# Per-head mean-square matmuls of the second block's producer, split into 64×64 array tiles, with the matching PSUM reads on the Vector engine

A Trainium2 kernel in raw Bass, reviewed for correctness before it was run.

## The reference

~~~python
import math
import jax, jax.numpy as jnp
from jax import lax
import numpy as np
D_MODEL = 1024
BATCH = 1
SEQ = 512
DEPTH = 2
POOL_WIDTH = D_MODEL // 4
FOURIER_WIDTH = D_MODEL // 4
ATTN_WIDTH = D_MODEL // 2
POOL_WINDOWS = (2, 4, 8, 16)
N_POOL_GROUPS = len(POOL_WINDOWS)
POOL_GROUP_DIM = POOL_WIDTH // N_POOL_GROUPS
N_FOURIER_GROUPS = 4
FOURIER_GROUP_DIM = FOURIER_WIDTH // N_FOURIER_GROUPS
ATTN_HEADS = 4
ATTN_HEAD_DIM = ATTN_WIDTH // (2 * ATTN_HEADS)
ATTN_V_DIM = 2 * ATTN_HEAD_DIM
Q_BLOCK = 128
D_FF = 2816
IN_COLS = POOL_WIDTH + FOURIER_WIDTH + 3 * ATTN_WIDTH
NORM_EPS = 1e-6
def alibi_slopes(n_heads):
    return jnp.array([2.0 ** (-8.0 * (i + 1) / n_heads) for i in range(n_heads)], dtype=jnp.float32)
def lambda_init_fn(layer_idx):
    return 0.8 - 0.6 * math.exp(-0.3 * layer_idx)
def rmsnorm(x, g):
    xf = x.astype(jnp.float32)
    y = xf * lax.rsqrt(jnp.mean(xf * xf, axis=-1, keepdims=True) + NORM_EPS)
    return (y * g.astype(jnp.float32)).astype(x.dtype)
def swiglu(x, w_gate, w_up, w_down):
    return (jax.nn.silu(x @ w_gate) * (x @ w_up)) @ w_down
def pool_mixer(a, pool_w, pool_scale):
    B, S, _ = a.shape
    af = a.reshape(B, S, N_POOL_GROUPS, POOL_GROUP_DIM).astype(jnp.float32)
    prefix = jnp.concatenate(
        [jnp.zeros((B, 1, N_POOL_GROUPS, POOL_GROUP_DIM), jnp.float32), jnp.cumsum(af, axis=1)], axis=1)
    t = jnp.arange(S)
    outs = []
    for g, w in enumerate(POOL_WINDOWS):
        left = w // 2
        right = w - 1 - left
        hi = jnp.minimum(t + right + 1, S)
        lo = jnp.maximum(t - left, 0)
        pg = prefix[:, :, g]
        win_sum = jnp.take(pg, hi, axis=1) - jnp.take(pg, lo, axis=1)
        cnt = (hi - lo).astype(jnp.float32)[None, :, None]
        outs.append(win_sum / cnt - af[:, :, g])
    m = jnp.stack(outs, axis=2).astype(a.dtype)
    y = jnp.einsum('bsgc,gcd->bsgd', m, pool_w).reshape(B, S, POOL_WIDTH)
    return y * pool_scale
def fourier_mixer(f, fourier_w):
    B, S, _ = f.shape
    f4 = f.reshape(B, S, N_FOURIER_GROUPS, FOURIER_GROUP_DIM).astype(jnp.float32)
    y = jnp.real(jnp.fft.fft2(f4, axes=(1, 3), norm='ortho'))
    y = y.astype(f.dtype).reshape(B, S, FOURIER_WIDTH)
    return y @ fourier_w
def diff_attention(q, k, v, lam, lam_init, head_norm):
    B, S = q.shape[0], q.shape[1]
    n_blk = S // Q_BLOCK
    scale = ATTN_HEAD_DIM ** -0.5
    slopes = alibi_slopes(ATTN_HEADS)
    kpos = jnp.arange(S, dtype=jnp.float32)
    qb = q.reshape(B, n_blk, Q_BLOCK, ATTN_HEADS, 2, ATTN_HEAD_DIM).transpose(1, 0, 2, 3, 4, 5)
    def one_block(args):
        q_blk, i = args
        qpos = (i * Q_BLOCK + jnp.arange(Q_BLOCK)).astype(jnp.float32)
        bias = -slopes[:, None, None] * jnp.abs(qpos[:, None] - kpos[None, :])
        s = jnp.einsum('bqhjd,bkhjd->bhjqk', q_blk, k).astype(jnp.float32) * scale + bias[None, :, None]
        p = jax.nn.softmax(s, axis=-1)
        attn = p[:, :, 0] - lam.astype(jnp.float32) * p[:, :, 1]
        return jnp.einsum('bhqk,bkhe->bqhe', attn.astype(v.dtype), v)
    o = lax.map(one_block, (qb, jnp.arange(n_blk)))
    o = o.transpose(1, 0, 2, 3, 4).reshape(B, S, ATTN_HEADS, ATTN_V_DIM)
    o = rmsnorm(o, head_norm.reshape(ATTN_HEADS, ATTN_V_DIM)) * (1.0 - lam_init)
    return o.reshape(B, S, ATTN_WIDTH)
def first_inputs(seed: int = 0) -> dict:
    key = jax.random.key(seed)
    ks = jax.random.split(key, 24)
    f32 = jnp.float32
    def nrm(k, shape, fan_in):
        return jax.random.normal(k, shape, f32) * (fan_in ** -0.5)
    def gain(k, shape):
        return 1.0 + 0.05 * jax.random.normal(k, shape, f32)
    return {
        "x": jax.random.normal(ks[0], (BATCH, SEQ, D_MODEL), f32),
        "ffn1_norm": gain(ks[1], (DEPTH, D_MODEL)),
        "ffn1_w_gate": nrm(ks[2], (DEPTH, D_MODEL, D_FF), D_MODEL),
        "ffn1_w_up": nrm(ks[3], (DEPTH, D_MODEL, D_FF), D_MODEL),
        "ffn1_w_down": nrm(ks[4], (DEPTH, D_FF, D_MODEL), D_FF),
        "mix_norm": gain(ks[5], (DEPTH, D_MODEL)),
        "w_in": nrm(ks[6], (DEPTH, D_MODEL, IN_COLS), D_MODEL),
        "pool_w": nrm(ks[7], (DEPTH, N_POOL_GROUPS, POOL_GROUP_DIM, POOL_GROUP_DIM), POOL_GROUP_DIM),
        "pool_scale": gain(ks[8], (DEPTH, POOL_WIDTH)),
        "fourier_w": nrm(ks[9], (DEPTH, FOURIER_WIDTH, FOURIER_WIDTH), FOURIER_WIDTH),
        "lam_q1": 0.1 * jax.random.normal(ks[10], (DEPTH, ATTN_HEAD_DIM), f32),
        "lam_k1": 0.1 * jax.random.normal(ks[11], (DEPTH, ATTN_HEAD_DIM), f32),
        "lam_q2": 0.1 * jax.random.normal(ks[12], (DEPTH, ATTN_HEAD_DIM), f32),
        "lam_k2": 0.1 * jax.random.normal(ks[13], (DEPTH, ATTN_HEAD_DIM), f32),
        "attn_head_norm": gain(ks[14], (DEPTH, ATTN_WIDTH)),
        "w_out": nrm(ks[15], (DEPTH, D_MODEL, D_MODEL), D_MODEL),
        "ffn2_norm": gain(ks[16], (DEPTH, D_MODEL)),
        "ffn2_w_gate": nrm(ks[17], (DEPTH, D_MODEL, D_FF), D_MODEL),
        "ffn2_w_up": nrm(ks[18], (DEPTH, D_MODEL, D_FF), D_MODEL),
        "ffn2_w_down": nrm(ks[19], (DEPTH, D_FF, D_MODEL), D_FF),
        "final_norm": gain(ks[20], (D_MODEL,)),
    }
def first_block(x, ffn1_norm, ffn1_w_gate, ffn1_w_up, ffn1_w_down, mix_norm, w_in, pool_w, pool_scale,
              fourier_w, lam_q1, lam_k1, lam_q2, lam_k2, attn_head_norm, w_out,
              ffn2_norm, ffn2_w_gate, ffn2_w_up, ffn2_w_down, final_norm):
    B, S, _ = x.shape
    c0 = POOL_WIDTH
    c1 = c0 + FOURIER_WIDTH
    c2 = c1 + ATTN_WIDTH
    c3 = c2 + ATTN_WIDTH
    for l in range(DEPTH):
        h = rmsnorm(x, ffn1_norm[l])
        x = x + 0.5 * swiglu(h, ffn1_w_gate[l], ffn1_w_up[l], ffn1_w_down[l])
        h = rmsnorm(x, mix_norm[l])
        p = h @ w_in[l]
        a = p[..., :c0]
        f = p[..., c0:c1]
        q = p[..., c1:c2].reshape(B, S, ATTN_HEADS, 2, ATTN_HEAD_DIM)
        k = p[..., c2:c3].reshape(B, S, ATTN_HEADS, 2, ATTN_HEAD_DIM)
        v = p[..., c3:].reshape(B, S, ATTN_HEADS, ATTN_V_DIM)
        lam_init = lambda_init_fn(l)
        lam = (jnp.exp(jnp.sum(lam_q1[l].astype(jnp.float32) * lam_k1[l].astype(jnp.float32)))
               - jnp.exp(jnp.sum(lam_q2[l].astype(jnp.float32) * lam_k2[l].astype(jnp.float32)))
               + lam_init)
        y_pool = pool_mixer(a, pool_w[l], pool_scale[l])
        y_four = fourier_mixer(f, fourier_w[l])
        y_attn = diff_attention(q, k, v, lam, lam_init, attn_head_norm[l]).astype(x.dtype)
        y = jnp.concatenate([y_pool, y_four, y_attn], axis=-1) @ w_out[l]
        x = x + y
        h = rmsnorm(x, ffn2_norm[l])
        x = x + 0.5 * swiglu(h, ffn2_w_gate[l], ffn2_w_up[l], ffn2_w_down[l])
    return rmsnorm(x, final_norm)
HEAD_DIM = 64
N_HEADS_MOBA = 6
N_HEADS_DIL = 6
N_HEADS_MEM = 4
D_MOBA = N_HEADS_MOBA * HEAD_DIM
D_DIL = N_HEADS_DIL * HEAD_DIM
D_MEM = N_HEADS_MEM * HEAD_DIM
D_MIX = D_MOBA + D_DIL + D_MEM
D_IN = 4 * D_MOBA + 4 * D_DIL + 2 * D_MEM
N_MEM = 256
MOBA_BLOCK = 256
MOBA_TOPK = 3
MOBA_Q_CHUNK = 32
DIL_PATTERNS = ((128, 1), (512, 4), (2048, 16))
ROPE_THETA = 10000.0
EPS = 1e-6
def rms_norm(x, g):
    xf = x.astype(jnp.float32)
    y = xf * lax.rsqrt(jnp.mean(xf * xf, axis=-1, keepdims=True) + EPS)
    return (y * g.astype(jnp.float32)).astype(x.dtype)
def rope(x):
    T = x.shape[2]
    half = HEAD_DIM // 2
    inv = ROPE_THETA ** (-jnp.arange(half, dtype=jnp.float32) / half)
    ang = jnp.arange(T, dtype=jnp.float32)[:, None] * inv[None, :]
    cos, sin = jnp.cos(ang), jnp.sin(ang)
    x1 = x[..., :half].astype(jnp.float32)
    x2 = x[..., half:].astype(jnp.float32)
    out = jnp.concatenate([x1 * cos - x2 * sin, x2 * cos + x1 * sin], axis=-1)
    return out.astype(x.dtype)
def to_heads(t, n):
    B, T, _ = t.shape
    return t.reshape(B, T, n, HEAD_DIM).transpose(0, 2, 1, 3)
def from_heads(t):
    B, H, T, dh = t.shape
    return t.transpose(0, 2, 1, 3).reshape(B, T, H * dh)
def moba_attention(q, k, v):
    B, H, T, dh = q.shape
    nb = -(-T // MOBA_BLOCK)
    Tp = nb * MOBA_BLOCK
    pad = ((0, 0), (0, 0), (0, Tp - T), (0, 0))
    q, k, v = jnp.pad(q, pad), jnp.pad(k, pad), jnp.pad(v, pad)
    kb = k.reshape(B, H, nb, MOBA_BLOCK, dh)
    vb = v.reshape(B, H, nb, MOBA_BLOCK, dh)
    k_mean = jnp.mean(kb.astype(jnp.float32), axis=3)
    topk = min(MOBA_TOPK, nb - 1)
    n_chunks = Tp // MOBA_Q_CHUNK
    q_chunks = q.reshape(B, H, n_chunks, MOBA_Q_CHUNK, dh).transpose(2, 0, 1, 3, 4)
    b_ix = jnp.arange(B)[:, None, None, None]
    h_ix = jnp.arange(H)[None, :, None, None]
    scale = dh ** -0.5
    def one_chunk(args):
        ci, qc = args
        start = ci * MOBA_Q_CHUNK
        c = start // MOBA_BLOCK
        q_pos = start + jnp.arange(MOBA_Q_CHUNK)
        k_pos = c * MOBA_BLOCK + jnp.arange(MOBA_BLOCK)
        own_k = lax.dynamic_index_in_dim(kb, c, axis=2, keepdims=False)
        own_v = lax.dynamic_index_in_dim(vb, c, axis=2, keepdims=False)
        s_own = jnp.einsum('bhqd,bhkd->bhqk', qc, own_k).astype(jnp.float32) * scale
        s_own = jnp.where(k_pos[None, :] <= q_pos[:, None], s_own, -jnp.inf)
        if topk == 0:
            p = jax.nn.softmax(s_own, axis=-1).astype(vb.dtype)
            return jnp.einsum('bhqk,bhkd->bhqd', p, own_v)
        gate = jnp.einsum('bhqd,bhnd->bhqn', qc.astype(jnp.float32), k_mean)
        gate = jnp.where(jnp.arange(nb) < c, gate, -jnp.inf)
        _, idx = lax.top_k(gate, topk)
        valid = idx < c
        sel_k = kb[b_ix, h_ix, idx]
        sel_v = vb[b_ix, h_ix, idx]
        s_sel = jnp.einsum('bhqd,bhqnkd->bhqnk', qc, sel_k).astype(jnp.float32) * scale
        s_sel = jnp.where(valid[..., None], s_sel, -jnp.inf)
        s_sel = s_sel.reshape(B, H, MOBA_Q_CHUNK, topk * MOBA_BLOCK)
        p = jax.nn.softmax(jnp.concatenate([s_own, s_sel], axis=-1), axis=-1).astype(vb.dtype)
        p_own = p[..., :MOBA_BLOCK]
        p_sel = p[..., MOBA_BLOCK:].reshape(B, H, MOBA_Q_CHUNK, topk, MOBA_BLOCK)
        return (jnp.einsum('bhqk,bhkd->bhqd', p_own, own_v)
                + jnp.einsum('bhqnk,bhqnkd->bhqd', p_sel, sel_v))
    out = lax.map(one_chunk, (jnp.arange(n_chunks, dtype=jnp.int32), q_chunks))
    return out.transpose(1, 2, 0, 3, 4).reshape(B, H, Tp, dh)[:, :, :T]
def dilated_attention(q, k, v):
    B, H, T, dh = q.shape
    scale = dh ** -0.5
    outs, lses = [], []
    for window, dil in DIL_PATTERNS:
        W = window // dil
        n = -(-T // (W * dil))
        L = n * W * dil
        pad = ((0, 0), (0, 0), (0, L - T), (0, 0))
        def split(t):
            return jnp.pad(t, pad).reshape(B, H, n, W, dil, dh).transpose(0, 1, 4, 2, 3, 5)
        qs, ks, vs = split(q), split(k), split(v)
        prev = ((0, 0), (0, 0), (0, 0), (1, 0), (0, 0), (0, 0))
        k_cat = jnp.concatenate([jnp.pad(ks, prev)[:, :, :, :-1], ks], axis=4)
        v_cat = jnp.concatenate([jnp.pad(vs, prev)[:, :, :, :-1], vs], axis=4)
        s = jnp.einsum('bhrnqd,bhrnkd->bhrnqk', qs, k_cat).astype(jnp.float32) * scale
        i = jnp.arange(W)[:, None]
        j = jnp.arange(2 * W)[None, :]
        band = (j >= i) & (j <= i + W)
        first = (jnp.arange(n)[:, None, None] > 0) | (j[None] >= W)
        s = jnp.where(band[None] & first, s, -jnp.inf)
        lse = jax.nn.logsumexp(s, axis=-1)
        p = jnp.exp(s - lse[..., None]).astype(v.dtype)
        o = jnp.einsum('bhrnqk,bhrnkd->bhrnqd', p, v_cat)
        outs.append(o.transpose(0, 1, 3, 4, 2, 5).reshape(B, H, L, dh)[:, :, :T])
        lses.append(lse.transpose(0, 1, 3, 4, 2).reshape(B, H, L)[:, :, :T])
    w = jax.nn.softmax(jnp.stack(lses, axis=0), axis=0)
    o_all = jnp.stack(outs, axis=0).astype(jnp.float32)
    return jnp.einsum('pbht,pbhtd->bhtd', w, o_all).astype(q.dtype)
def memory_attention(q, k, v):
    s = jnp.einsum('bhqd,bhkd->bhqk', q, k).astype(jnp.float32) * (HEAD_DIM ** -0.5)
    p = jax.nn.softmax(s, axis=-1).astype(v.dtype)
    return jnp.einsum('bhqk,bhkd->bhqd', p, v)
def hybrid_layer(x, mem, norm_g, w_in, w_out, mem_norm_g, w_mem_kv, qk_g):
    h = rms_norm(x, norm_g)
    proj = jnp.einsum('btd,de->bte', h, w_in)
    sizes = [D_MOBA] * 4 + [D_DIL] * 4 + [D_MEM] * 2
    cuts = [int(c) for c in np.cumsum(sizes)[:-1]]
    a_q, a_k, a_v, a_g, b_q, b_k, b_v, b_g, m_q, m_g = jnp.split(proj, cuts, axis=-1)
    qa = rope(rms_norm(to_heads(a_q, N_HEADS_MOBA), qk_g[0]))
    ka = rope(rms_norm(to_heads(a_k, N_HEADS_MOBA), qk_g[1]))
    oa = from_heads(moba_attention(qa, ka, to_heads(a_v, N_HEADS_MOBA)))
    qb = rope(rms_norm(to_heads(b_q, N_HEADS_DIL), qk_g[2]))
    kb = rope(rms_norm(to_heads(b_k, N_HEADS_DIL), qk_g[3]))
    ob = from_heads(dilated_attention(qb, kb, to_heads(b_v, N_HEADS_DIL)))
    mkv = jnp.einsum('bmd,de->bme', rms_norm(mem, mem_norm_g), w_mem_kv)
    m_k, m_v = jnp.split(mkv, 2, axis=-1)
    qm = rms_norm(to_heads(m_q, N_HEADS_MEM), qk_g[4])
    km = rms_norm(to_heads(m_k, N_HEADS_MEM), qk_g[5])
    om = from_heads(memory_attention(qm, km, to_heads(m_v, N_HEADS_MEM)))
    y = jnp.concatenate([oa * jax.nn.silu(a_g), ob * jax.nn.silu(b_g), om * jax.nn.silu(m_g)], axis=-1)
    return x + jnp.einsum('bte,ed->btd', y, w_out)
def second_inputs(seed: int = 0) -> dict:
    key = jax.random.key(seed)
    ks = jax.random.split(key, 10)
    f32 = jnp.float32
    x = jax.random.normal(ks[0], (BATCH, SEQ, D_MODEL), f32)
    mem = jax.random.normal(ks[1], (BATCH, N_MEM, D_MODEL), f32)
    norm_g = 1.0 + 0.02 * jax.random.normal(ks[2], (DEPTH, D_MODEL), f32)
    w_in = jax.random.normal(ks[3], (DEPTH, D_MODEL, D_IN), f32) * D_MODEL ** -0.5
    w_out = jax.random.normal(ks[4], (DEPTH, D_MIX, D_MODEL), f32) * (D_MIX ** -0.5) / math.sqrt(2 * DEPTH)
    mem_norm_g = 1.0 + 0.02 * jax.random.normal(ks[5], (DEPTH, D_MODEL), f32)
    w_mem_kv = jax.random.normal(ks[6], (DEPTH, D_MODEL, 2 * D_MEM), f32) * D_MODEL ** -0.5
    qk_g = 1.0 + 0.02 * jax.random.normal(ks[7], (DEPTH, 6, HEAD_DIM), f32)
    return {"x": x, "mem": mem, "norm_g": norm_g, "w_in": w_in, "w_out": w_out,
            "mem_norm_g": mem_norm_g, "w_mem_kv": w_mem_kv, "qk_g": qk_g}
def second_block(x, mem, norm_g, w_in, w_out, mem_norm_g, w_mem_kv, qk_g):
    for layer in range(DEPTH):
        x = hybrid_layer(x, mem, norm_g[layer], w_in[layer], w_out[layer],
                         mem_norm_g[layer], w_mem_kv[layer], qk_g[layer])
    return x
def setup_inputs(seed=0):
    out = dict(first_inputs(seed))
    for name, value in second_inputs(seed + 1).items():
        if name != "x":
            out[name + "_2"] = value
    return out
def reference(
    x, ffn1_norm, ffn1_w_gate, ffn1_w_up, ffn1_w_down, mix_norm, w_in, pool_w, pool_scale,
    fourier_w, lam_q1, lam_k1, lam_q2, lam_k2, attn_head_norm, w_out, ffn2_norm, ffn2_w_gate,
    ffn2_w_up, ffn2_w_down, final_norm, mem_2, norm_g_2, w_in_2, w_out_2, mem_norm_g_2,
    w_mem_kv_2, qk_g_2,
):
    x = first_block(
        x, ffn1_norm, ffn1_w_gate, ffn1_w_up, ffn1_w_down, mix_norm, w_in, pool_w, pool_scale,
        fourier_w, lam_q1, lam_k1, lam_q2, lam_k2, attn_head_norm, w_out, ffn2_norm,
        ffn2_w_gate, ffn2_w_up, ffn2_w_down, final_norm,
    )
    return second_block(
        x, mem_2, norm_g_2, w_in_2, w_out_2, mem_norm_g_2, w_mem_kv_2, qk_g_2,
    )
_drawn_inputs = setup_inputs
def setup_inputs(seed=0):
    import zlib
    import numpy as np
    out = dict(_drawn_inputs(seed))
    spreads = {}
    factors = {'mem_2': 2.718, 'norm_g_2': 8.0, 'mem_norm_g_2': 8.0, 'qk_g_2': 8.0}
    for name, (base, spread) in spreads.items():
        noise = np.random.default_rng([zlib.crc32(name.encode()), seed]).standard_normal(out[name].shape)
        drawn = base * np.exp(spread * noise) if base else spread * noise
        out[name] = __import__('jax').numpy.asarray(drawn.astype(out[name].dtype))
    for name, factor in factors.items():
        out[name] = (out[name] * factor).astype(out[name].dtype)
    return out
~~~

## The kernel before

This version passed the check below.

Parts that the change does not touch are left out, as marked.

~~~python
from contextlib import ExitStack
import math
import numpy as np
import concourse.bass as bass
from concourse import mybir
F32 = mybir.dt.float32
F32R = mybir.dt.float32r
ALU = mybir.AluOpType
ACT = mybir.ActivationFunctionType
AX_X = mybir.AxisListType.X
P = 128
D = 1024
T = 512
KB = D // P
TB = T // P
LAYERS = 2
FF = 2816
FB = FF // P
PANEL = 2048
LO_PARTS = 4
EPS = 1e-6
MASKED = -1e30
UP_PANELS = FB
DOWN_PANELS = FB // 2
FFN_PANELS = UP_PANELS + DOWN_PANELS
MIX_PANELS = 12
OUT_PANELS = 4
LAYER1_PANELS = 2 * FFN_PANELS + MIX_PANELS + OUT_PANELS
GROUPS = 8
LAYER2_PANELS = 2 * GROUPS + OUT_PANELS
BASE2 = LAYERS * LAYER1_PANELS
ALL_PANELS = BASE2 + LAYERS * LAYER2_PANELS
SPARE_PANELS = 2
DOWN_ORDER = [4, 5, 6, 7, 0, 1, 2, 3]
DONE_ORDER = [0, 1, 4, 6, 7, 5, 2, 3]
X_PAIRS = [0, 4, 6, 2]
SUM_BANK = 4
HEADS1 = 4
UNITS1 = HEADS1 * TB
SLOPES = [2.0 ** (-8.0 * (i + 1) / HEADS1) for i in range(HEADS1)]
PAD = 8
WINDOWS = (2, 4, 8, 16)
TOE = 2 * T - P
G_FFN1, G_MIX, G_FFN2, G_POOL, G_HEAD, G_KEEP, G_LAM, NV1 = 0, 8, 16, 24, 26, 30, 31, 32
G_NORM, G_MEM, G_QK, NV2 = 0, 8, 16, 32
C_ID, C_MEAN, C_HALF, C_HEAD, C_EPS = range(5)
NC = 5 * P + 1
MIX_ORDER = (
# ... lines 49 to 59 left out
MIX_UNITS = [(kind, c, i % 4 if i < BEFORE1 else 2 + c, ends) for i, (kind, c, ends) in enumerate(MIX_ORDER)]
FILL_STEPS = {5: 20, 7: 21, 8: 22, 9: 23, 10: 24, 11: 25}
NORM_STEPS = {UNITS1 + 1: 0, UNITS1 + 2: 1, UNITS1 + 4: 2, UNITS1 + 7: 3}
WHOLE = ("q", "k", "v")
NORMED = ("a", "f")
NU = len(MIX_UNITS)
NORMED_BEFORE = [sum(u[0] in NORMED for u in MIX_UNITS[:i]) for i in range(NU + 1)]
SPLIT_BEFORE = [sum(u[0] not in WHOLE for u in MIX_UNITS[:i]) for i in range(NU + 1)]
READY_BEFORE = [sum(u[3] is None for u in MIX_UNITS[:i]) for i in range(NU + 1)]
READY1 = READY_BEFORE[NU]
STEPS = 8
MEM_UNITS = 2 * TB
GROUP_PAIRS = GROUPS - 2
# ... lines 73 to 85 left out
LAG_ATT = 1
LAG_TR = 2
LAG_OUT = 3
LAG_Y = 4
Y_ORDER = [6, 7, 0, 1, 2, 3, 4, 5]
# ... lines 91 to 147 left out
def build(nc, x, mem, stream, vecs1, vecs2, final_g, lamv, consts, dist, masks, recip, rope, out):
    ctx = ExitStack()
    with ctx:
        def sb(name, shape, dt=F32, stack=ctx):
            return stack.enter_context(nc.sbuf_tensor(name, shape, dt))
        def sem(name):
            return ctx.enter_context(nc.semaphore(name))
# ... lines 155 to 181 left out
        eps = cst[:, NC - 1:NC]
        def const(i):
            return cst[:, i * P:(i + 1) * P]
        ffn = ExitStack()
# ... lines 186 to 234 left out
        ps = ctx.enter_context(nc.psum_tensor("ps", [P, 8, 512], F32))
# ... lines 236 to 353 left out
        def _(pe):
# ... lines 355 to 362 left out
            def first_panel(n, p, s):
# ... lines 364 to 374 left out
                pe.wait_ge(square_sum, n + 1)
                pe.matmul(ps[:, SUM_BANK, :], const(C_MEAN), sq[:, 0, :], start=True, stop=True).then_inc(mean_ready, 1)
            def up(p, c, s):
                panel(p)
# ... lines 379 to 383 left out
                mm.then_inc(panel_done, 1)
            def down(p, d, s, F, first=False, last=False):
                panel(p)
                w = [t[:, s, :].rearrange("p (f n) -> p f n", f=2) for t in (w_hi, w_lo)]
# ... lines 388 to 397 left out
            def feed_forward(n, F, p0, odd):
# ... lines 399 to 404 left out
                if n == 0:
                    two_up(1)
                    pe.wait_ge(mem_sq, 2)
                    pe.matmul(ps[:, 5, 0:256], const(C_MEAN), mem_sqs[:, 0, 0:256],
                              start=True, stop=True).then_inc(mem_sum, 1)
                with pe.Fori(2 if n == 0 else 1, FB // 2) as i:
                    two_up(i)
# ... lines 412 to 435 left out
            def mixer1(l, n, p0):
# ... lines 437 to 541 left out
                for s in range(UNITS1 + 6):
                    if s < UNITS1:
# ... lines 544 to 546 left out
                        for j in range(2):
                            r, c = slice(64 * j, 64 * j + 64), slice(P * b, P * b + P)
                            mm = pe.matmul(ps[:, j, :], q_sb[r, h, c], k_sb[r, h, :], start=True, stop=True)
                        mm.then_inc(s_scores, 1)
                    if 3 <= s <= UNITS1 + 2:
# ... lines 552 to 555 left out
                        for kb in range(TB):
                            mm = pe.transpose(ps[:, 4 + u % 2, P * kb:P * kb + P],
                                              att1[:, u % 2, P * kb:P * kb + P], const(C_ID))
                        mm.then_inc(s_tr, 1)
                    if s >= 5 and (s - 5) % 2 == 1 and s - 5 < UNITS1:
# ... lines 561 to 570 left out
                    if s >= 6 and (s - 6) % TB == TB - 1 and s - 6 < UNITS1:
                        h = (s - 6) // TB
                        if h:
                            pe.wait_ge(s_oraw, (HEADS1 - 1) * l + h)
                        pe.matmul(ps[:, 7 - h % 2, :], const(C_EPS), dg[:, h, :], start=True, stop=False)
                        pe.wait_ge(s_osq, HEADS1 * l + h + 1)
                        pe.matmul(ps[:, 7 - h % 2, :], const(C_HEAD), sq[:, 0, :],
                                  start=False, stop=True).then_inc(s_osum, 1)
                    fill(s)
                project_out(p0 + MIX_PANELS, 1, lambda k: pe.wait_ge(s_y, HEADS1 * l + k - 3),
# ... lines 581 to 591 left out
            def head_mean(G, j, width):
                pe.wait_ge(hn_in, 2 * G + j + 1)
                pe.matmul(ps[:, 5 + 2 * j, 0:width], const(C_HALF), sq[:, j, 0:width],
                          start=True, stop=True).then_inc(hn_mm, 1)
            def scores(stage, u):
                b, w = u % TB, slice(0, stage.widths[u])
                c = slice(P * b, P * b + P)
                for h in range(2):
# ... lines 600 to 602 left out
                    else:
                        q, k = qk[r, 0, c], qk[r, 1, w]
                    mm = pe.matmul(ps[:, h, w], q, k, start=True, stop=True)
                return mm
            def outputs(stage, u):
# ... lines 608 to 617 left out
            def attention_step(here, before, s, produce):
# ... lines 619 to 636 left out
                    outputs(stage, u).then_inc(t_o, 1)
                unit = lagged(here, before, s, LAG_TR)
                if unit:
                    stage, u = unit
                    pe.wait_ge(t_att, stage.u0 + u + 1)
                    if not stage.memory:
                        pe.wait_ge(t_thi, stage.u0 + u)
                    elif u >= 2:
                        pe.wait_ge(t_thi, stage.u0 + u - 1)
                    for h in range(2):
                        for kb in range(stage.widths[u] // P):
                            if stage.memory:
                                n = 256 * h + P * kb
                                dst, src = ps[:, 2 + u % 2, n:n + P], att2[:, h, 256 * (u % 2) + P * kb:256 * (u % 2) + P * kb + P]
                            else:
                                dst, src = ps[:, 2 + h, P * kb:P * kb + P], att2[:, h, P * kb:P * kb + P]
                            mm = pe.transpose(dst, src, const(C_ID))
                    mm.then_inc(t_tr, 1)
                if produce:
                    produce(s)
                if here and not here.memory and s == 3:
                    pe.wait_ge(v_in, 7 * here.l + here.gi)
                    pe.wait_ge(t_y, GROUPS * here.l + here.gi)
                    for tb in range(TB):
                        mm = pe.transpose(ps[:, 5, P * tb:P * tb + P],
                                          hraw[:, 0, P * tb:P * tb + P], const(C_ID))
                    mm.then_inc(v_tr, 1)
            def pieces(p, c, bank, ks):
                w = chunk_slices(p % 2)
                for k in ks:
                    if c == 0 and k % 2 == 0:
                        part(p, k // 2)
                    mm = three(ps[:, bank, :], w[0][:, k, c, :], w[1][:, k, c, :],
                               h_hi[:, k, :], h_lo[:, k, :], k == 0, k == KB - 1)
                if KB - 1 in ks:
                    mm.then_inc(panel_done if c else chunk_ready, 1)
            def producer(l, gi):
                base = BASE2 + LAYER2_PANELS * l
                G = GROUPS * l + gi + 1
                p_gv = base + 2 * (gi + 1) + 1
                p_qk = base + 2 * (gi + 2)
                more = gi + 2 < GROUPS
                halves = [range(KB // 2), range(KB // 2, KB)]
                quarters = [range(KB // 4 * i, KB // 4 * (i + 1)) for i in range(4)]
                def mean(j):
                    pe.matmul(ps[:, 7, :], const(C_HALF), sq[:, j, :], start=True, stop=True).then_inc(hn_mm, 1)
                def step(s):
                    if gi == 1 and s == 0:
                        pieces(p_gv - 1, 1, 4, range(KB))
                    if s == 0 and not more:
                        pe.wait_ge(xs_ready, 12 * l + 2 * (gi - 1) + 1)
                    if s == 2:
                        pe.wait_ge(hn_in, 2 * G + 2)
                    if not more:
                        pieces(p_gv, s // 4, (6, 4)[s // 4], quarters[s % 4])
                    elif s < 4:
                        pieces(p_gv, s // 2, (7, 4)[s // 2], halves[s % 2])
                    else:
                        if s == 6:
                            pe.wait_ge(v_in, 7 * l + gi + 1)
                        pieces(p_qk, s // 2 - 2, (6, 4)[s // 2 - 2], halves[s % 2])
                    if s == 2:
                        if more:
                            pe.wait_ge(gate_raw, 7 * l + gi + 1)
                        mean(0)
                    if s == 3:
                        pe.wait_ge(hn_ms, 2 * G + 1)
                        mean(1)
                return step
            def stack2(l):
                n = 3 * LAYERS + l
                p0 = BASE2 + LAYER2_PANELS * l
                g0 = GROUPS * l
                pe.wait_ge(memh_ready, 8 * (l + 1))
                for c in range(4):
                    pe.wait_ge(x_ready, 8 * n + DONE_ORDER.index(c) + 1)
                    mem_chunk(c, p0, mh_hi, mh_lo, 256)
                for j in range(2):
                    head_mean(g0, j, 256)
                pe.wait_ge(h_ready, 8 * n + KB)
                mem_chunk(0, p0 + 2, h_hi, h_lo, T)
                pe.wait_ge(square_sum, n + 1)
                mm = pe.matmul(ps[:, 6, :], const(C_MEAN), y[:, 0, :], start=True, stop=True)
                if l == 0:
                    mm = pe.matmul(ps[:, 4, :], const(C_MEAN), prob2[:, 1, :], start=True, stop=True)
                mm.then_inc(mean_ready, 1)
                mem_chunk(1, p0 + 2, h_hi, h_lo, T)
                pe.wait_ge(hn_ms, 2 * g0 + 2)
                head_mean(g0 + 1, 0, T)
                pe.wait_ge(v_in, 7 * l + 1)
                mem_chunk(2, p0 + 2, h_hi, h_lo, T)
                head_mean(g0 + 1, 1, T)
                pe.wait_ge(scale_in, l + 1)
                for c in range(2):
                    for tb in range(2):
                        mm = pe.transpose(ps[:, 4, 256 * tb + P * c:256 * tb + P * c + P],
                                          hraw[:, c, P * tb:P * tb + P], const(C_ID))
                mm.then_inc(v_tr, 1)
                mem_chunk(3, p0 + 2, h_hi, h_lo, T)
# ... lines 736 to 760 left out
            pe.matmul(ps[:, 7, 0:4], newt[0:64, 0, 0:P], hraw[0:64, 0, 0:4],
                      start=True, stop=True).then_inc(lam_mm, 1)
            pe.wait_ge(in_cst, 16)
            for l in range(LAYERS):
# ... lines 765 to 772 left out
        def _(act):
# ... lines 774 to 781 left out
            def guesses(src, width, done):
                w = slice(0, width)
                act.activation(guess[:, 0, w], src, ACT.Abs_reciprocal_sqrt, bias=eps)
                act.activation(ms[:, 0, w], src, ACT.Identity, bias=eps)
                act.drain()
                act.activation(newt[:, 0, w], guess[:, 0, w], ACT.Square).then_inc(done, 1)
            def pair_guesses(width):
                w = slice(0, width)
                act.activation(guess[:, :, w], ms[:, :, w], ACT.Abs_reciprocal_sqrt)
                act.drain()
                act.activation(newt[:, :, w], guess[:, :, w], ACT.Square).then_inc(hn_guess, 1)
            def gain1(l, at):
                return v1_all[:, NV1 * l + at:NV1 * l + at + KB]
            def gained(n, gain, last_panel=None, odd=0, h_used=False, begin=False):
                def square(i):
                    slot = (sq[:, 0, :], sq[:, 1, :], hraw[:, 0, :], hraw[:, 1, :],
                            ps[:, 4, :], ps[:, 6, :], ps[:, 7, :], ps[:, 5, :])[i]
                    act.activation(slot, x_sb[:, DONE_ORDER[i], :], ACT.Square).then_inc(square_ready, 1)
# ... lines 800 to 821 left out
            def gained2(n, gain, last_panel, h_used):
# ... lines 823 to 837 left out
                for i in range(KB - 2, KB):
                    square(i)
            def feed_forward(F, p0, odd, before_two=False):
                def two_silu(i):
                    for e in range(2):
# ... lines 843 to 865 left out
            def mixer1(l, p0):
# ... lines 867 to 909 left out
                for s in range(UNITS1 + 7):
                    if s - 1 in FILL_STEPS:
                        unit_high(FILL_STEPS[s - 1])
                    if s >= 6 and (s - 6) % TB == TB - 1 and s - 6 < UNITS1:
                        h = (s - 6) // TB
                        act.wait_ge(s_o, 2 * (HEADS1 * l + h + 1))
                        act.activation(sq[:, 0, :], ps[:, 6 + h % 2, :], ACT.Square).then_inc(s_osq, 1)
                    if s >= 7 and (s - 7) % TB == TB - 1 and s - 7 < UNITS1:
                        h = (s - 7) // TB
                        act.wait_ge(s_osum, HEADS1 * l + h + 1)
                        if h >= 2:
                            act.wait_ge(s_y, HEADS1 * l + h - 1)
                        act.activation(ms[:, h % 2, :], ps[:, 7 - h % 2, :], ACT.Copy).then_inc(s_oms, 1)
                        if h >= 2 and s > UNITS1 + 2:
                            head_guess(h)
# ... lines 925 to 952 left out
                for j in range(OUT_PANELS - 1):
                    split_after(p0 + MIX_PANELS + j, (j + 1) % 2)
            def head_norm_in(j, bank, width, gain):
                w = slice(0, width)
                g = v2_all[:, bass.ds(gain, 1)]
                act.activation(xs[:, j, w], ps[:, bank, w], ACT.Copy, scale=g)
                act.activation(sq[:, j, w], ps[:, bank, w], ACT.Square).then_inc(hn_in, 1)
            def mean_square(i, j, bank, width):
                w = slice(0, width)
                act.wait_ge(hn_mm, i + 1)
                act.activation(ms[:, j, w], ps[:, bank, w], ACT.Identity, bias=eps).then_inc(hn_ms, 1)
            def query_out(l, gi):
                G = GROUPS * l + gi
                act.wait_ge(chunk_ready, 2 * G + 1)
                act.activation(sq[:, 0, :], ps[:, 6, :], ACT.Square).then_inc(hn_in, 1)
                act.wait_ge(hn_out, G)
                act.activation(xs[:, 0, :], ps[:, 6, :], ACT.Copy,
                               scale=v2_all[:, bass.ds(NV2 * l + G_QK + 2 * gi, 1)]).then_inc(xs_ready, 1)
            def key_out(l, gi):
                p = BASE2 + LAYER2_PANELS * l + 2 * gi
                act.wait_ge(panel_done, p + 1)
                act.activation(xs[:, 1, :], ps[:, 4, :], ACT.Copy,
                               scale=v2_all[:, bass.ds(NV2 * l + G_QK + 2 * gi + 1, 1)]).then_inc(xs_ready, 1)
                act.activation(sq[:, 1, :], ps[:, 4, :], ACT.Square).then_inc(hn_in, 1)
                split(p + 2, 0)
            def second_split(l, gi):
# ... lines 979 to 981 left out
            def attention_step(here, before, s, produce):
# ... lines 983 to 1033 left out
                if here and s == 4 and not here.last:
                    act.wait_ge(hn_ms, 2 * (GROUPS * here.l + here.gi + 1) + 2)
                    pair_guesses(T)
                if here and s == 5 and not here.last:
# ... lines 1038 to 1044 left out
            def stack2(l):
# ... lines 1046 to 1075 left out
                split(p0 + 4, 0)
                act.wait_ge(hn_ms, 2 * g0 + 4)
                pair_guesses(T)
                act.wait_ge(v_tr, 7 * l + 1)
# ... lines 1080 to 1117 left out
        def _(dve):
# ... lines 1119 to 1134 left out
            def add_squares(n):
# ... lines 1136 to 1141 left out
                dve.drain()
                dve.tensor_tensor(sq[:, 0, :], ps[:, 7, :], sq[:, 0, :], ALU.add).then_inc(square_sum, 1)
            def add_squares2(n, weighted):
                def add(out, i, acc, w):
                    if w is None:
                        return dve.tensor_tensor(out, y[:, i, :], acc, ALU.add)
# ... lines 1148 to 1162 left out
            def update(done, scale, n=None, gain=None, lag=1):
                for i in range(KB + lag):
                    if i < KB:
                        m = DONE_ORDER[i]
                        dve.wait_ge(*done(i))
                        dve.scalar_tensor_tensor(out=x_sb[:, m, :], in0=ps[:, m, :], scalar=scale, in1=x_sb[:, m, :],
                                                 op0=ALU.mult, op1=ALU.add).then_inc(x_ready, 1)
                    if n is not None and 0 <= i - lag < KB:
                        low(n, i - lag, gain)
                if n is not None and n < 3 * LAYERS:
                    add_squares(n)
            def feed_forward(n, F, p0, o0, next_n, next_gain):
                dve.wait_ge(guess_ready, n + 1)
                newton(T)
                def two_gated(i):
                    for e in range(2):
                        dve.wait_ge(panel_done, p0 + 2 * i + e + 1)
                        c = bass.ds(2 * i + e, 1)
                        dve.tensor_tensor(hraw[:, e, :], ps[:, 2 * e, :], rstd, ALU.mult).then_inc(gate_in, 1)
                        dve.tensor_tensor(sq[:, e, :], ps[:, 2 * e + 1, :], rstd, ALU.mult).then_inc(gate_up_out, 1)
                        dve.drain()
                        dve.wait_ge(silu_ready, FB * F + 2 * i + e + 1)
# ... lines 1185 to 1187 left out
                        dve.drain()
                        remainder(hid_lo[:, c, :], sq[:, e:e + 1, :], hid_hi[:, c, :]).then_inc(hid_ready, 1)
                if n == 0:
                    two_gated(0)
# ... lines 1192 to 1196 left out
                    dve.tensor_tensor(mem_sqs[:, 0, 0:256], mem_sqs[:, 0, 0:256], mem_sqs[:, 0, 256:512],
                                      ALU.add).then_inc(mem_sq, 1)
                    two_gated(1)
                    dve.wait_ge(mem_sum, 1)
# ... lines 1201 to 1222 left out
            def pool_block(l, c):
# ... lines 1224 to 1226 left out
                w0, w1 = win[:, 0, :], win[:, 1, :]
                dve.tensor_tensor(w0[:, 1:n], a[:, 0:n - 1], a[:, 1:n], ALU.add)
                dve.drain()
                if c == 0:
                    dve.tensor_tensor(w1[up, 2:n - 1], w0[up, 1:n - 2], w0[up, 3:n], ALU.add)
                else:
                    dve.tensor_tensor(w1[:, 2:n - 1], w0[:, 1:n - 2], w0[:, 3:n], ALU.add)
                    dve.drain()
                    dve.tensor_tensor(w0[:, 4:n - 3], w1[:, 2:n - 5], w1[:, 6:n - 1], ALU.add)
                    dve.drain()
                    dve.tensor_tensor(w1[up, 8:n - 7], w0[up, 4:n - 11], w0[up, 12:n - 3], ALU.add)
                dve.drain()
                t = slice(PAD, PAD + T)
                if c == 0:
                    dve.wait_ge(in_mix, 32 * l + 32)
                for rows, w in ((slice(0, 64), w0), (up, w1)):
                    dve.tensor_tensor(hraw[rows, c, :], w[rows, t], rec_sb[rows, c, :], ALU.mult)
                dve.drain()
                dve.tensor_tensor(hraw[:, c, :], hraw[:, c, :], a[:, t], ALU.subtract)
# ... lines 1246 to 1249 left out
            def mixer1(l, n, p0):
# ... lines 1251 to 1256 left out
                def unit_done(i):
                    kind, c, bank, ends = MIX_UNITS[i]
                    if ends is None:
                        dve.wait_ge(unit_ready, READY1 * l + READY_BEFORE[i + 1])
                    else:
                        dve.wait_ge(panel_done, p0 + ends + 1)
                def unit_whole(i):
                    kind, c, bank, ends = MIX_UNITS[i]
                    src = ps[:, bank, :]
                    unit_done(i)
                    if kind == "v":
# ... lines 1268 to 1273 left out
                def unit_low(i):
                    kind, c, bank, ends = MIX_UNITS[i]
                    src = ps[:, bank, :]
                    if kind in NORMED:
                        unit_done(i)
                        src = hraw[:, i % 2, :]
                        dve.scalar_tensor_tensor(out=src, in0=ps[:, bank, :], scalar=1.0, in1=rstd,
                                                 op0=ALU.mult, op1=ALU.mult).then_inc(unit_in, 1)
                        dve.drain()
# ... lines 1283 to 1296 left out
                for i in range(BEFORE1):
                    kind, c, bank, ends = MIX_UNITS[i]
                    if (kind, c) in (("q", 2), ("k", 1)):
                        pool_block(l, int(kind == "k"))
# ... lines 1301 to 1309 left out
                for s in range(UNITS1 + 8):
                    if s < UNITS1:
# ... lines 1312 to 1318 left out
                        for j in range(2):
                            ins = dve.tensor_tensor_reduce(prob1[:, s % 2, j, :], ps[:, j, :],
                                                           bias[:, h % 2, T - P - P * b:2 * T - P - P * b],
                                                           1.0, 3e38, ALU.add, ALU.min, nmx[:, s % 2, j:j + 1])
                        ins.then_inc(s_max, 1)
                    if 1 <= s <= UNITS1:
# ... lines 1325 to 1330 left out
                        dve.reciprocal(rsum[:, u % 2, 1:2], ssum[:, u % 2, 1:2])
                        dve.tensor_scalar(dg[:, h, P * b:P * b + P], const(C_ID), first, first, ALU.mult, ALU.mult)
                        dve.drain()
                        dve.scalar_tensor_tensor(out=rsum[:, u % 2, 0:1], in0=rsum[:, u % 2, 1:2], scalar=nlam_all[:, l:l + 1],
                                                 in1=first, op0=ALU.mult, op1=ALU.mult)
                        dve.drain()
                        dve.scalar_tensor_tensor(out=att1[:, u % 2, :], in0=prob1[:, u % 2, 1, :],
                                                 scalar=rsum[:, u % 2, 0:1], in1=prob1[:, u % 2, 0, :],
                                                 op0=ALU.mult, op1=ALU.add).then_inc(s_att, 1)
                    if s - 1 in FILL_STEPS:
                        unit_low(FILL_STEPS[s - 1])
# ... lines 1342 to 1346 left out
                        h = NORM_STEPS[s]
                        dve.wait_ge(s_oguess, HEADS1 * l + h + 1)
                        newton(T, first=h % 2)
                        src = q_sb[:, h, :] if h < HEADS1 - 1 else ps[:, 6 + h % 2, :]
                        dve.scalar_tensor_tensor(out=hraw[:, 0, :], in0=src, scalar=v1_all[:, NV1 * l + G_HEAD + h:NV1 * l + G_HEAD + h + 1],
                                                 in1=guess[:, h % 2, :], op0=ALU.mult, op1=ALU.mult)
                        dve.drain()
                        dve.tensor_copy(h_hi[:, 4 + h, :], hraw[:, 0, :])
                        dve.drain()
                        remainder(h_lo[:, 4 + h, :], hraw[:, 0, :], h_hi[:, 4 + h, :]).then_inc(s_y, 1)
                project_out(p0 + MIX_PANELS, 18 * l + KB - 1, n + 1, v1_all[:, NV1 * l + G_FFN2:NV1 * l + G_FFN2 + KB])
            def head_root(G, width):
                dve.wait_ge(hn_guess, G + 1)
                newton(width, 2)
            def head_norm(width, scales, dst):
                w = slice(0, width)
                for j in range(2):
                    ins = dve.scalar_tensor_tensor(out=dst[:, j, w], in0=xs[:, j, w], scalar=scales[j],
                                                   in1=guess[:, j, w], op0=ALU.mult, op1=ALU.mult)
                ins.then_inc(hn_out, 1)
            def attention_step(here, before, s, produce):
                unit = lagged(here, before, s, 0)
                if unit:
                    stage, u = unit
                    b, w = u % TB, slice(0, stage.widths[u])
                    dve.wait_ge(t_scores, stage.u0 + u + 1)
                    if stage.memory:
                        dve.tensor_reduce(mx[:, u % 2, :], ps[:, 0:2, w], AX_X, ALU.max)
                        dve.drain()
                        dve.tensor_scalar(nmx[:, u % 2, :], mx[:, u % 2, :], -1.0, None, ALU.mult).then_inc(t_max, 1)
                    else:
                        dve.wait_ge(t_att, stage.u0 + u - (u == 0 and before.memory))
                        dve.memset(tick[:], 0.0)
                        for h in range(2):
                            ins = dve.tensor_tensor_reduce(prob2[:, h, w], ps[:, h, w],
                                                           mask[:, stage.branch, T - P - P * b:T],
                                                           1.0, 3e38, ALU.add, ALU.min, nmx[:, u % 2, h:h + 1])
                        ins.then_inc(t_max, 1)
                if here and here.memory and s == 0:
                    dve.wait_ge(panel_done, BASE2 + LAYER2_PANELS * here.l + 4)
                    for c in range(2):
                        ins = dve.tensor_tensor(y[:, 6 + c, :], ps[:, 2 + c, :], scale2[:], ALU.mult)
                    ins.then_inc(gate_raw, 1)
                if here and s == 4 and not here.last:
                    G = GROUPS * here.l + here.gi + 1
                    head_ms(2 * G + 1, 1, 7)
                if here and s == 6 and not here.last:
                    head_norm(T, (-0.125, 1.0), qk)
                unit = lagged(here, before, s, LAG_ATT)
                if unit:
                    stage, u = unit
                    o = 256 * (u % 2) if stage.memory else 0
                    w = slice(o, o + stage.widths[u])
                    dve.wait_ge(t_exp, stage.u0 + u + 1)
                    if stage.memory and u >= 2:
                        dve.wait_ge(t_tr, stage.u0 + u - 1)
                    ins = dve.reciprocal(rsum[:, u % 2, :], ssum[:, u % 2, :])
                    if stage.memory:
                        dve.drain()
                        for h in range(2):
                            ins = dve.tensor_scalar(att2[:, h, w], prob2[:, h, w], rsum[:, u % 2, h:h + 1], None, ALU.mult)
                        ins.then_inc(t_att, 1)
                    else:
                        ins.then_inc(t_rsum, 1)
                unit = lagged(here, before, s, LAG_Y)
                if unit and ends_group(unit[1]):
                    stage, u = unit
                    c = 6 + u // TB if stage.memory else stage.gi - 2
                    dve.wait_ge(t_o, stage.outs0 + u // TB + 1)
                    dve.tensor_tensor(y[:, c, :], y[:, c, :], ps[:, 5, :], ALU.mult).then_inc(t_y, 1)
                if here and here.l == 0 and here.gi in (2, 3) and s % 2:
                    k = TB * (here.gi - 2) + s // 2
                    dve.scalar_tensor_tensor(out=x_sb[:, k, :], in0=x_sb[:, k, :], scalar=fin_g[:, k:k + 1],
                                             in1=y[:, 5, :], op0=ALU.mult, op1=ALU.mult)
                if produce:
                    produce(s)
            def head_ms(i, j, bank):
                dve.wait_ge(hn_mm, i + 1)
                dve.tensor_tensor(ms[:, j, :], ps[:, bank, :], eps2[:], ALU.add).then_inc(hn_ms, 1)
            def producer(l, gi):
                G = GROUPS * l + gi + 1
                p_gv = BASE2 + LAYER2_PANELS * l + 2 * (gi + 1) + 1
                more = gi + 2 < GROUPS
                def rotate(j):
                    dve.wait_ge(turned, 64 * (12 * l + 2 * (gi - 1) + j + 1))
                    dve.tensor_tensor(xs[:, j, :], xs[:, j, :], rope_sb[:, 0, :], ALU.mult)
                    dve.tensor_tensor(hraw[:, 1, :], hraw[:, 1, :], rope_sb[:, 1, :], ALU.mult)
                    dve.drain()
                    dve.tensor_tensor(xs[:, j, :], xs[:, j, :], hraw[:, 1, :], ALU.add).then_inc(hn_rot, 1)
                def step(s):
                    if s == 1:
                        rotate(0)
                    if s == (2 if more else 4):
                        dve.wait_ge(chunk_ready, 2 * G + 2)
                        dve.tensor_tensor(y[:, gi - 1, :], ps[:, 7 if more else 6, :], scale2[:], ALU.mult).then_inc(gate_raw, 1)
                    if s == 3:
                        head_ms(2 * G, 0, 7)
                        rotate(1)
                    if s == (4 if more else STEPS - 1):
                        dve.wait_ge(panel_done, p_gv + 1)
                        dve.tensor_tensor(hraw[:, 0, :], ps[:, 4, :], scale2[:], ALU.mult).then_inc(v_in, 1)
                    if s == 5:
                        head_root(G, T)
                return step
            def memory_norm(l):
                for k in range(KB):
                    g = v2_all[:, bass.ds(NV2 * l + G_MEM + k, 1)]
                    dve.tensor_scalar(mh_hi[:, k, :], memn[:, k, :], g, None, ALU.mult)
                    dve.drain()
                    dve.scalar_tensor_tensor(out=mh_lo[:, k, :], in0=memn[:, k, :], scalar=g,
                                             in1=mh_hi[:, k, :].bitcast(F32), op0=ALU.mult,
                                             op1=ALU.subtract).then_inc(memh_ready, 1)
            def stack2(l):
                n = 3 * LAYERS + l
                p0 = BASE2 + LAYER2_PANELS * l
                g0 = GROUPS * l
                add_squares2(n, l == 0)
                head_root(g0, 256)
                head_norm(256, (1.0, 1.0), km)
                dve.wait_ge(mean_ready, n + 1)
                if l == 0:
                    dve.tensor_scalar(prob2[:, 1, :], ps[:, 6, :], EPS, None, ALU.add)
                    dve.drain()
                    dve.scalar_tensor_tensor(out=prob2[:, 0, :], in0=prob2[:, 1, :], scalar=EPS, in1=ps[:, 4, :],
                                             op0=ALU.mult, op1=ALU.add).then_inc(scale_in, 1)
                else:
                    dve.tensor_scalar(prob2[:, 0, :], ps[:, 6, :], EPS, None, ALU.add).then_inc(scale_in, 1)
                dve.drain()
                dve.tensor_scalar(eps2[:], prob2[:, 0, :], EPS, None, ALU.mult)
                dve.drain()
                head_ms(2 * g0 + 2, 0, 5)
                dve.wait_ge(scale_guess, l + 1)
                a, b = slice(0, 2 - l), slice(2, 4 - l)
                dve.scalar_tensor_tensor(out=y[:, b, :], in0=prob2[:, a, :], scalar=0.5, in1=y[:, b, :],
                                         op0=ALU.mult, op1=ALU.mult)
                dve.drain()
                dve.scalar_tensor_tensor(out=scale2[:], in0=y[:, 2, :], scalar=1.5, in1=att2[:, 0, :],
                                         op0=ALU.subtract, op1=ALU.mult, reverse0=True)
                if l == 0:
                    dve.scalar_tensor_tensor(out=y[:, 5, :], in0=y[:, 3, :], scalar=1.5, in1=att2[:, 1, :],
                                             op0=ALU.subtract, op1=ALU.mult, reverse0=True)
                dve.drain()
                head_ms(2 * g0 + 3, 1, 7)
                head_root(g0 + 1, T)
                head_norm(T, (0.125, 0.125), mq)
# ... lines 1492 to 1545 left out
            for l in range(LAYERS):
                stack2(l)
def blocks(w, cols):
    r, n = w.shape
    return w.reshape(r // P, P, n // cols, cols).transpose(2, 1, 0, 3).reshape(n // cols, P, -1)
def weight_stream(inp, const):
    out = np.zeros((ALL_PANELS + SPARE_PANELS, P, PANEL), np.float32)
    at = 0
# ... lines 1554 to 1563 left out
    for l in range(LAYERS):
        feed_forward(inp["ffn1_w_gate"][l], inp["ffn1_w_up"][l], inp["ffn1_w_down"][l])
        w_in = blocks(inp["w_in"][l], 2 * P)
        put(w_in[:4])
        put(const["chan"][None])
        put(w_in[4:6])
        put(inp["w_in"][l][:, 1536:].reshape(2, KB // 2, P, 512).transpose(0, 2, 1, 3).reshape(2, P, PANEL))
        put(const["seq"])
        four = inp["fourier_w"][l].reshape(2, P, 2 * P).transpose(1, 0, 2).reshape(P, 4 * P)
        pool = np.zeros((P, 2, P), np.float32)
# ... lines 1574 to 1592 left out
def kernel(**inputs):
    import concourse.bacc as bacc
    from concourse.bass_utils import run_bass_kernel_spmd as run
    inp = {k: np.asarray(v) for k, v in inputs.items()}
    const = shape_constants()
    start = [0.8 - 0.6 * math.exp(-0.3 * l) for l in range(LAYERS)]
    f = np.float32
# ... lines 1600 to 1608 left out
    arrays = {
        "x": feature_major(inp["x"]), "mem": feature_major(inp["mem_2"]),
        "stream": weight_stream(inp, const),
        "vecs1": np.concatenate(vecs1, 1), "vecs2": np.concatenate(vecs2, 1),
        "final_g": columns(inp["final_norm"]), "lamv": lamv, "consts": const["consts"],
# ... lines 1614 to 1618 left out
    args = [nc.dram_tensor(f"in_{k}", a.shape, mybir.dt.from_np(a.dtype), kind="ExternalInput").ap()
            for k, a in arrays.items()]
    args.append(nc.dram_tensor("out_x", (P, KB, T), F32, kind="ExternalOutput").ap())
# ... lines 1622 to 1627 left out
~~~

## The change

The per-head mean of squares uses a block-diagonal matrix, so a full 128×128 matmul spends half the array on zeros. The change issues four 64×64 matmuls of 256 columns, one on each quarter of the array, so that they can run together and take about half the streaming time. For the second 256 columns the two heads come out on each other's partitions. `head_ms` gains a `turned_half` form that swaps them back while adding the epsilon term.

~~~diff
--- before.py
+++ after.py
@@ -678,9 +678,12 @@
                 more = gi + 2 < GROUPS
                 halves = [range(KB // 2), range(KB // 2, KB)]
                 quarters = [range(KB // 4 * i, KB // 4 * (i + 1)) for i in range(4)]
                 def mean(j):
-                    pe.matmul(ps[:, 7, :], const(C_HALF), sq[:, j, :], start=True, stop=True).then_inc(hn_mm, 1)
+                    for r, c, t in ((0, 0, 0), (1, 1, 0), (0, 1, 1), (1, 0, 1)):
+                        rows, cols, t = slice(64 * r, 64 * r + 64), slice(64 * c, 64 * c + 64), slice(256 * t, 256 * t + 256)
+                        mm = pe.matmul(ps[cols, 7, t], const(C_HALF)[rows, rows], sq[rows, j, t], start=True, stop=True)
+                    mm.then_inc(hn_mm, 1)
                 def step(s):
                     if gi == 1 and s == 0:
                         pieces(p_gv - 1, 1, 4, range(KB))
                     if s == 0 and not more:
@@ -1388,9 +1391,9 @@
                         ins = dve.tensor_tensor(y[:, 6 + c, :], ps[:, 2 + c, :], scale2[:], ALU.mult)
                     ins.then_inc(gate_raw, 1)
                 if here and s == 4 and not here.last:
                     G = GROUPS * here.l + here.gi + 1
-                    head_ms(2 * G + 1, 1, 7)
+                    head_ms(2 * G + 1, 1, 7, True)
                 if here and s == 6 and not here.last:
                     head_norm(T, (-0.125, 1.0), qk)
                 unit = lagged(here, before, s, LAG_ATT)
                 if unit:
@@ -1419,11 +1422,18 @@
                     dve.scalar_tensor_tensor(out=x_sb[:, k, :], in0=x_sb[:, k, :], scalar=fin_g[:, k:k + 1],
                                              in1=y[:, 5, :], op0=ALU.mult, op1=ALU.mult)
                 if produce:
                     produce(s)
-            def head_ms(i, j, bank):
+            def head_ms(i, j, bank, turned_half=False):
                 dve.wait_ge(hn_mm, i + 1)
-                dve.tensor_tensor(ms[:, j, :], ps[:, bank, :], eps2[:], ALU.add).then_inc(hn_ms, 1)
+                if turned_half:
+                    t = slice(256, T)
+                    dve.tensor_tensor(ms[:, j, 0:256], ps[:, bank, 0:256], eps2[:, 0:256], ALU.add)
+                    for o, n in ((0, 64), (64, 0)):
+                        ins = dve.tensor_tensor(ms[o:o + 64, j, t], ps[n:n + 64, bank, t], eps2[n:n + 64, t], ALU.add)
+                    ins.then_inc(hn_ms, 1)
+                else:
+                    dve.tensor_tensor(ms[:, j, :], ps[:, bank, :], eps2[:], ALU.add).then_inc(hn_ms, 1)
             def producer(l, gi):
                 G = GROUPS * l + gi + 1
                 p_gv = BASE2 + LAYER2_PANELS * l + 2 * (gi + 1) + 1
                 more = gi + 2 < GROUPS
@@ -1439,9 +1449,9 @@
                     if s == (2 if more else 4):
                         dve.wait_ge(chunk_ready, 2 * G + 2)
                         dve.tensor_tensor(y[:, gi - 1, :], ps[:, 7 if more else 6, :], scale2[:], ALU.mult).then_inc(gate_raw, 1)
                     if s == 3:
-                        head_ms(2 * G, 0, 7)
+                        head_ms(2 * G, 0, 7, True)
                         rotate(1)
                     if s == (4 if more else STEPS - 1):
                         dve.wait_ge(panel_done, p_gv + 1)
                         dve.tensor_tensor(hraw[:, 0, :], ps[:, 4, :], scale2[:], ALU.mult).then_inc(v_in, 1)
~~~

## The check

The check is the build for the chip, then a run in the instruction-level simulator with its race detector on. The run must end, and the outputs must be finite and agree with the reference within bounds. The ways it can end:

A. it passes
B. a data race: two accesses to the same memory (SBUF, PSUM or DRAM) that nothing orders, a PSUM bank conflict among them
C. a semaphore race: a wait that different increments can meet, or an increment or clear that is not ordered with a wait and can change what the wait sees
D. deadlock or hang: instructions wait on each other for ever, whether the build finds the cycle, the simulator stops, or the run times out
E. NaN or inf turns up in an output or on the way
F. wrong values: finite, but they differ from the reference by more than the check allows
G. a read of memory that was never written or still holds another tile's data, or an access out of bounds
H. the build refuses the kernel: no space, an operand or instruction that the hardware rules do not allow, or a check of the builder such as low-precision accumulation
I. the chip stops the program with an error

## The review, before the run

**Indices and values.** The four tiles write these parts of bank 7:
- (0,0,0): partitions 0-63, columns 0-255, from `sq` rows 0-63.
- (1,1,0): partitions 64-127, columns 0-255, from rows 64-127.
- (0,1,1): partitions 64-127, columns 256-511, from rows 0-63.
- (1,0,1): partitions 0-63, columns 256-511, from rows 64-127.

All 128×512 words are written once. `head_ms(..., True)` reads columns 256-511 with `(o, n)` = (0, 64) and (64, 0), which undoes the exchange. `eps2` comes from a `C_MEAN` product that is equal on every partition, so reading its other half is harmless. The diagonal blocks of `C_HALF` are the only nonzero ones. Values are right.

**Callers.** Producer means have G = GROUPS·l + gi + 1. Both consumers, `head_ms(2 * G, 0, 7, True)` and `head_ms(2 * G + 1, 1, 7, True)`, were changed. `stack2` keeps `head_mean` and the unturned `head_ms`. Safe.

**Semaphores.** `mean` still raises `hn_mm` once, on the last of four matmuls. `head_ms` still raises `hn_ms` once, on the last of three adds. Counts are unchanged. One increment on the last of several same-engine operations is already the pattern in `head_norm` and `scores`. No deadlock.

**Reuse of `sq`, `ms` and bank 7 across engines.** `pe.wait_ge(hn_in, 2 * G + 2)` covers both `sq` slots. `gate_raw` protects bank 7 from the gate read. `pe.wait_ge(hn_ms, 2 * G + 1)` holds mean(1) until the DVE has read mean(0). These are the old orderings over the old bytes.

**DVE operands.** Each add has one PSUM and one SBUF input starting on the same partition (0 or 64). Only the output moves to the other half. There is no pair of SBUF inputs in different quadrants. The three writes are disjoint and need no drain between them.

**Written bits.** Each `start=True` clears the bits of the whole bank on its quadrants, so (0,1,1) clears the bits left by (1,1,0). The data stay and nothing accumulates afterwards. The four packed transposes into bank 5 already rely on this.

**Build.** Row tiles at partition 64 already occur in `scores`. Whether a column tile at 64 occurs in `outputs` is not shown. The shapes [64,64]×[64,256] agree, and start partitions of 0 and 64 are legal. A refusal of fp32 here is a small risk.

**Least trusted: the four matmuls against each other in bank 7.** The old single matmul occupied the whole array. The four new ones occupy four distinct quarters and can be in flight together; the layout only pays if they are.

Tiles (0,0) and (1,0) then write partitions 0-63 of bank 7 from two different row tiles. Tiles (1,1) and (0,1) do the same on partitions 64-127. Disjoint columns (0-255 against 256-511) do not help, because a collision goes by bank and 32-partition quadrant.

The Trainium skill's page "PSUM — Partial Sum Buffer" says that different row tiles may not write one bank at the same time and that software must keep them apart. It reports an error for such writes into one bank and quadrant from 4 fp32 columns up; here each has 256. Its page "TensorE: Matmul & The Clock Gate" packs row and column tiles with one bank per row tile.

The kernel's own row-tiled pairs follow that: `scores` sends head h to `ps[:, h, w]`, and block one sends j to `ps[:, j, :]`. Here both rows use `ps[cols, 7, t]`. No wait or drain stands between the four, and `hn_mm` fires only after the last. In-order completion protects the readers but does not keep the writes from overlapping.

The issue order puts two diagonal tiles first, but nothing makes the third wait for the second. No line closes this. The open question is whether the detector judges two writes of the same engine in this way.

Chances: A 0.39, B 0.46, C 0.01, D 0.01, E 0.01, F 0.04, G 0.01, H 0.06, I 0.01.

Forecast: B

## The result

The version failed with a data race.

~~~text
PsumBankConflict: PSUM bank conflict (core 0): PE WRITE(ps) and the earlier PE WRITE(ps) both use PSUM bank 7, partitions 64-95, and nothing orders them: the earlier instruction is PE instruction #8254 and engine PE is only synchronized with PE instructions through #8236. PSUM collision: two Tensor Engine matmuls from different row tiles (stationary operands at SBUF partitions 64 and 0, tiling mode 64x64) write the same PSUM bank quadrant (partitions 64-127 and 64-127) without ordering. The PE array runs different row tiles of one tiling mode concurrently; on trn2 this is NRT error 1004 (PSUM_COLLISION) at 4 or more fp32 columns per matmul and silently wrong sums at 1-2 columns. Order the two with a semaphore wait, or put them on different banks. (neuron-cc's scheduler fences such pairs, in a pass concourse does not run; Tile serializes the accesses to each PSUM bank.)
Prior Instruction I-5894 :  PE Matmult out=[dt.float32@ps_set+265728:[[4096, 64], [1, 256]]] in=[dt.float32@sq_set+65536:[[1024, 64], [1, 256]], dt.float32@cst_set+41344:[[641, 64], [1, 64]]] start_tensor_calc=True stop_tensor_calc=True tile_size=(64, 64) tile_position=(64, 64) 
Current Instruction I-5895 :  PE Matmult out=[dt.float32@ps_set+265984:[[4096, 64], [1, 256]]] in=[dt.float32@sq_set+256:[[1024, 64], [1, 256]], dt.float32@cst_set+256:[[641, 64], [1, 64]]] start_tensor_calc=True stop_tensor_calc=True tile_size=(64, 64) tile_position=(0, 64) 
~~~

## Why

**The fault.** `mean` in the PE `producer` used to be one 128×128 matmul into bank 7. It is now four 64×64 tiles, issued in the order `((0, 0, 0), (1, 1, 0), (0, 1, 1), (1, 0, 1))`, and each writes `ps[cols, 7, t]`. The row tile comes from `rows` and the written partitions come from `cols`. Both row tiles therefore write both halves of the same bank.

**The two instructions, from their offsets.** A row of `ps` is 4096 words, a row of `sq` is 1024 and a row of `cst` is 641.
- I-5894 writes at 265728 = 64·4096 + 3584, and 3584 = 7·512. That is partition 64, bank 7, column 0. Its `sq` offset 65536 = 64·1024 is partition 64, slot 0. Its `cst` offset 41344 = 64·641 + 320, and 320 = 2·128 + 64, so it reads the lower diagonal block of `C_HALF`. This is tuple (1, 1, 0).
- I-5895 writes at 265984, which is 256 columns further in the same bank and on the same partitions. It reads `sq` at partition 0, column 256, slot 0, and `cst` at 256. This is tuple (0, 1, 1).

Both read slot 0 of `sq`, so this is a call of `mean(0)`. Its layer and group are not counted out here.

**The order of events.** The first two tiles write different partition halves and do not conflict. The third writes partitions 64-127 from row tile 0, right behind the second, which writes them from row tile 64. The two can run at once on the array. No wait stands between them: the loop contains none, and `mm.then_inc(hn_mm, 1)` comes after it. The waits that `step` makes at `s == 2`, such as `pe.wait_ge(hn_in, 2 * G + 2)`, come before the first tile of `mean(0)`. The tool states the same: the earlier write is PE instruction #8254, and PE is synchronized only through #8236. Disjoint columns do not help, since the rule goes by bank and quadrant. The fourth tile has the same conflict with the first on partitions 0-63, but the printed message does not name it.

**Repair.** None is shown. The smallest one that a run supports is to restore the single matmul in `mean` and drop both `True` arguments of `head_ms`, which gives back the version that passed. The two must go together: a full matmul read with `turned_half` would swap the heads in columns 256-511.

To keep the tiles, the second matmul could raise a new semaphore and PE could wait for it before the third. Matmuls complete in order, so that one wait covers the first two tiles. The last two then write different partition halves. This is the semaphore wait that the message proposes, and it would order the hardware rather than only quiet the check. It also gives up some of the overlap that the change wanted. One bank per row tile would serve too, but no free bank is shown. Both variants are not run.

**Nothing to do with it.** The `turned_half` reads on the Vector engine, the `hn_mm` and `hn_ms` counts and the `C_HALF` blocks play no part.

**Not settled.** Whether the values and the half-swap are right once the writes are ordered is argued in the review but not run. Whether any other fault follows this first one is also open.

## On a chip

Yes, by the Trainium skill's page "PSUM — Partial Sum Buffer": two matmuls from different row tiles of one tiling mode that write one bank and quadrant at the same time raise error 1004 from 4 fp32 columns up, and each write here has 256. The tool message says the same and adds that the fencing pass that would separate the pair is not run here. No chip run of this kernel is shown.

## The review in hindsight

The review was right, and it named the pair that the tool reported: "nothing makes the third wait for the second". The deciding step was to list, for each of the four tuples, the row tile, the partitions and the bank. That showed tiles (1,1) and (0,1) on partitions 64-127 of bank 7 from different rows. It then refused two comforts: disjoint columns, and completion in order, which "protects the readers but does not keep the writes from overlapping".

It also compared the new code with the kernel's own row-tiled pairs. `scores` uses `ps[:, h, w]`, one bank per head, and the changed lines do not separate their row tiles by bank. What it left open was whether the detector judges two writes of one engine, and the run answers that it does.

## What to carry to other kernels

When one matmul is split into array tiles, write down for each tile its row start, its output partitions and its bank. Two tiles of one tiling mode with different row starts must not share a bank and quadrant unless a wait or an explicit drain orders them, and different columns do not excuse them. Issue order on one engine and a semaphore on the last tile order the readers, not the tiles against each other. Giving each row tile its own bank removes this conflict between tiles; the other readers and writers of those banks must then be checked again.
